# A change to a kernel

A Trainium2 kernel in Tile. Each change is traced through the code before it is run; then its result is given, and at the end why.

## The inputs

From the reference program:

~~~python
D_MODEL = 1024
BATCH = 1
SEQ = 1024
DEPTH = 1
CHUNK = 64
N_LEFT_CHUNKS = 8
BAND = (N_LEFT_CHUNKS + 1) * CHUNK
ATT_HEADS = 8
ATT_HEAD_DIM = 64
D_ATT = ATT_HEADS * ATT_HEAD_DIM
D_CONV = D_MODEL // 2
CONV_WIDTH = 3
MAX_REL = 128
N_REL = 2 * MAX_REL + 1
EPS = 1e-6
NEG_BIG = -1e30
IN_SIZES = (D_ATT, D_ATT, D_ATT, D_ATT, D_CONV, D_CONV, D_CONV, D_CONV, D_MODEL, D_MODEL)
IN_COLS = sum(IN_SIZES)
IN_SPLITS = tuple(int(s) for s in np.cumsum(IN_SIZES)[:-1])
N_MEM = 256
HEAD_DIM = 64
A_HEADS = 8
A_WIDTH = A_HEADS * HEAD_DIM
IDX_HEADS = 4
IDX_DIM = 64
TOPK_MAX = 256
B_HEADS = 4
B_VDIM = 2 * HEAD_DIM
B_WIDTH = B_HEADS * B_VDIM
MIX_WIDTH = A_WIDTH + B_WIDTH
IN_SIZES_2 = (A_WIDTH, HEAD_DIM, HEAD_DIM, IDX_HEADS * IDX_DIM, IDX_DIM, IDX_HEADS,
            2 * B_HEADS * HEAD_DIM, 2 * B_HEADS * HEAD_DIM, B_WIDTH)
IN_COLS_2 = sum(IN_SIZES_2)
X_HEADS = 4
X_HEAD_DIM = D_MODEL // X_HEADS
D_FF = 2816
CONV_W = 3
ROPE_THETA = 10000.0
Q_BLOCK = 128
def setup_inputs(seed=0):
    out = dict(first_inputs(seed))
    for name, value in second_inputs(seed + 1).items():
        if name != "x":
            out[name + "_2"] = value
    return out
def setup_inputs(seed=0):
    import zlib
    import numpy as np
    out = dict(_drawn_inputs(seed))
    spreads = {}
    factors = {'rel_bias': 6.65,
     'conv_b': 5.764,
     'g_mix_2': 2.784,
     'g_qa_2': 8.0,
     'g_ka_2': 8.0,
     'g_qb_2': 5.704,
     'g_kb_2': 5.765,
     'lam_k1_2': 8.0,
     'g_xattn_2': 8.0,
     'g_mem_2': 8.0,
     'g_xq_2': 8.0,
     'g_xk_2': 8.0,
     'g_ffn_2': 4.126,
     'conv_b_2': 5.611}
    for name, (base, spread) in spreads.items():
        noise = np.random.default_rng([zlib.crc32(name.encode()), seed]).standard_normal(out[name].shape)
        drawn = base * np.exp(spread * noise) if base else spread * noise
        out[name] = __import__('jax').numpy.asarray(drawn.astype(out[name].dtype))
    for name, factor in factors.items():
        out[name] = (out[name] * factor).astype(out[name].dtype)
    return out
~~~

## The kernel

This version passes the check below. Parts that the changes do not touch are left out, as marked.

~~~python
import math
from contextlib import ExitStack
from itertools import chain
import concourse.bass as bass
import concourse.tile as tile
from concourse import mybir
F32 = mybir.dt.float32
F32R = mybir.dt.float32r
I32 = mybir.dt.int32
BF16 = mybir.dt.bfloat16
U16 = mybir.dt.uint16
AF = mybir.ActivationFunctionType
OP = mybir.AluOpType
AX = mybir.AxisListType
PSUM = bass.MemoryType.PSUM
DRAM = bass.MemoryType.DRAM
EPS = 1e-6
NEG = -1e30
LOWEST = -1.0e38
BIG = 3.0e38
LAM_INIT = 0.8 - 0.6 * math.exp(-0.3 * 0)
GELU_C = math.sqrt(2.0 / math.pi)
GV = {}
_o = 0
for _n, _w in (("norm", 8), ("final", 8), ("mix", 8), ("xattn", 8), ("mem", 8), ("ffn", 8), ("cw1", 12), ("cb1", 4),
               ("cw2", 66), ("cb2", 22), ("xq", 2), ("xk", 2)):
    GV[_n] = _o
    _o += _w
NGV = _o
BV = {}
_o = 0
for _n, _w in (("qa", 64), ("ka", 64), ("qb", 64), ("kb", 64), ("fr", 32)):
    BV[_n] = _o
    _o += _w
NBV = _o
def weave(main, fill, rate):
    m = f = 0.0
    alive = True
    for c in main:
        m += c
        while alive and f < rate * m:
            c2 = next(fill, None)
            if c2 is None:
                alive = False
            else:
                f += c2
    return fill
def later(tc, gen, n):
    while True:
        p = tc.cur_priority
        tc.cur_priority = p + n
        c = next(gen, None)
        tc.cur_priority -= n
        if c is None:
            return
        yield c
def iweave(main, fill, rate):
    m = f = 0.0
    alive = True
    for c in main:
        m += c
        yield c
        while alive and f < rate * m:
            c2 = next(fill, None)
            if c2 is None:
                alive = False
            else:
                f += c2
                yield c2
def drain(*streams):
    for s in streams:
        for _ in s:
            pass
DEPTH = 2
ORDER = (4, 3, 5, 2, 6, 1, 7, 0)
LAG = 7
LAG2 = 7
GATE = 7
TURN = 2
SEL = range(3, 33, 3)
class Kernel:
    BUFS = {"U": 32, "P": 6, "PT": 4, "wr": 1, "wh": 2, "wl": 2, "st": 24, "st2": 2, "S": 2, "T": 2, "A": 1, "D": 1}
    PS = ("S", "T", "A", "D")
    def __init__(self, ctx, tc, I, out, stop=None):
        self.tc, self.nc, self.I, self.out, self.stop = tc, tc.nc, I, out, stop
        self.n = 0
        self.sb = ctx.enter_context(tc.tile_pool(name="sb", bufs=1))
        self.ps = ctx.enter_context(tc.tile_pool(name="ps", bufs=1, space=PSUM))
        self.dr = ctx.enter_context(tc.tile_pool(name="dr", bufs=1, space=DRAM))
        self.ptags = ["P"]
        self.pn = 0
        self.clock = self.hist_next = 0.0
        self.hist = []
    def t(self, tag, shape, dt=F32, name=None):
        self.n += 1
        pool = self.ps if tag in self.PS else self.sb
        return pool.tile(shape, dt, tag=tag, name=f"{name or tag}{self.n}", bufs=self.BUFS[tag])
    def big(self, tag, dt=F32):
        return self.t(tag, [128, 1024], dt)
    def st(self, n=32, dt=F32):
        return self.t("st", [128, 32], dt)[:, :n]
    def const(self, shape, dt=F32, name=None):
        self.n += 1
        return self.sb.tile(shape, dt, tag=f"c{self.n}", name=f"{name}{self.n}", bufs=1)
    def act(self, out, in_, f=AF.Copy, **kw):
        return self.nc.scalar.activation(out, in_, f, **kw)
    def tt(self, out, a, b, op):
        return self.nc.vector.tensor_tensor(out, a, b, op=op)
    def stt(self, out, a, s, b, op0, op1):
        return self.nc.vector.scalar_tensor_tensor(out, a, s, b, op0=op0, op1=op1)
    def ts(self, out, a, s1, s2, op0, op1=None, **kw):
        if op1 is None:
            return self.nc.vector.tensor_scalar(out, a, s1, None, op0=op0, **kw)
        return self.nc.vector.tensor_scalar(out, a, s1, s2, op0=op0, op1=op1, **kw)
    def split(self, hi, lo, src, scale=None):
        if scale is None:
            self.act(hi, src)
            self.tt(lo, src, hi.bitcast(F32), OP.subtract)
        else:
            self.act(hi, src, scale=scale)
            self.stt(lo, src, scale, hi.bitcast(F32), OP.mult, OP.subtract)
    def after(self, ins, gate):
        if gate is not None:
            self.tc.add_manual_dep(ins.ins, gate.ins.name,
                                   mybir.DependencyInfo(mybir.DependencyClass.Sync, mybir.DependencyReason.DATA),
                                   reason="load no earlier than its place")
    def load(self, x, ap, gate=None):
        self.after(self.nc.sync.dma_start(x, ap), gate)
        return x
    def ago(self, ns):
        for t, ins in reversed(self.hist):
            if t <= self.clock - ns:
                return ins
        return self.hist[0][1]
    def dspill(self, src):
        self.n += 1
        dt = self.dr.tile([128, 1024], F32, name=f"sp{self.n}", tag=f"sp{self.n}", bufs=1)
        self.nc.gpsimd.dma_start(dt, src)
        return dt
    pool_lo = False
    pre = {}
    def w(self, ap, tag="wr", gate=None):
        n = ap.shape[-1]
        raw = self.load(self.t(tag, [128, n]), ap, gate)
        hi = self.t("wh", [128, n], F32R)
        lo = self.t("wl", [128, n], F32R)
        self.act(hi, raw)
        if self.pool_lo:
            self.nc.gpsimd.tensor_tensor(lo, raw, hi.bitcast(F32), op=OP.subtract)
        else:
            self.tt(lo, raw, hi.bitcast(F32), OP.subtract)
        return hi, lo
    def mm(self, out, l, r, start, stop):
        self.last = self.nc.tensor.matmul(out, l, r, start=start, stop=stop, skip_group_check=True)
        self.clock += max(60.0, math.prod(r.shape[1:]) / (0.6 if l.dtype == F32 else 2.4))
        if self.clock > self.hist_next:
            self.hist.append((self.clock, self.last))
            self.hist_next = self.clock + 1000.0
        return self.last
    def mm3(self, out, lh, ll, rh, rl, start, stop):
        self.mm(out, lh, rh, start, False)
        self.mm(out, ll, rh, False, False)
        self.mm(out, lh, rl, False, stop)
    def dense(self, ps, w, x, half, wo=0, rot=0):
        wh, wl = w
        sl = slice(half * 512, half * 512 + 512)
        n = len(x)
        for k in range(n):
            kk = (k + rot) % n
            xh, xl = x[kk]
            c = wo + kk * 128
            self.mm3(ps, wh[:, c:c + 128], wl[:, c:c + 128], xh[:, sl], xl[:, sl], k == 0, k == n - 1)
    def dense_full(self, wap, x, w=None, wo=0, rot=0):
        if w is None:
            w = self.w(wap)
        ps = self.t("S", [128, 1024])
        for half in range(2):
            self.dense(ps[:, half * 512:half * 512 + 512], w, x, half, wo=wo, rot=rot)
        return ps
    def rsqrt(self, v, n):
        sh, y, g = self.st(n, I32), self.st(n), self.st(n)
        self.ts(sh, v.bitcast(I32), 1, None, OP.logical_shift_right)
        self.ts(y.bitcast(I32), sh, -1.0, float(0x5F3759DF), OP.mult, OP.add)
        for _ in range(3):
            self.stt(g, y, -0.5, y, OP.mult, OP.mult)
            self.tt(g, g, v, OP.mult)
            self.stt(y, g, 1.5, y, OP.add, OP.mult)
        return y
    def col_sums(self, acc, nt):
        ps = self.t("A", [128, 512])
        for j in range(nt):
            self.mm(ps[:, j:j + 1], acc[:, j * 128:j * 128 + 128], self.ones[:, 0:1], j == 0, j == nt - 1)
        return ps[:, :nt]
    def bcast(self, r, ps, n):
        for j in range(n):
            self.nc.tensor.transpose(ps[:, j * 128:j * 128 + 128], r[:, j:j + 1].to_broadcast([128, 128]), self.ident)
    def mean_rsqrt(self, ps, nt, inv):
        v = self.st(nt)
        self.ts(v, ps, inv, EPS, OP.mult, OP.add)
        return self.rsqrt(v, nt)
    def add_sq(self, acc, x, first, scale=None, pool=False):
        kw = {} if scale is None else {"scale": scale}
        if first:
            self.act(acc, x, AF.Square, **kw)
        else:
            sq = self.big("P")[:, :acc.shape[-1]]
            self.act(sq, x, AF.Square, **kw)
            if pool:
                self.nc.gpsimd.tensor_tensor(acc, acc, sq, op=OP.add)
            else:
                self.tt(acc, acc, sq, OP.add)
    def gv(self, name, k):
        return self.gvec[:, GV[name] + k:GV[name] + k + 1]
    def dump(self, tiles):
        for k, x in enumerate(tiles):
            self.nc.sync.dma_start(self.out[k], x)
        return True
    def dump_hl(self, pairs):
        for k, (hi, lo) in enumerate(pairs):
            x = self.big("P")
            self.tt(x, hi.bitcast(F32), lo.bitcast(F32), OP.add)
            self.nc.sync.dma_start(self.out[k], x)
        return True
    def setup(self):
        nc, I = self.nc, self.I
        self.gvec = self.const([128, NGV], name="gvec")
        nc.scalar.dma_start(self.gvec, I["gv"])
        bv = self.bvec = self.const([128, NBV], name="bvec")
        nc.scalar.dma_start(bv, I["bv"].to_broadcast([128, NBV]))
        self.posi = self.const([128, 8], I32, name="posi")
        nc.scalar.dma_start(self.posi, I["pos"])
        self.ident = self.const([128, 128], name="ident")
        nc.gpsimd.memset(self.ident, 0.0)
        nc.gpsimd.affine_select(self.ident, self.ident, pattern=[[-1, 128]], compare_op=OP.not_equal, fill=1.0,
                                base=0, channel_multiplier=1)
        self.ones = self.const([128, 1], name="ones")
        nc.gpsimd.memset(self.ones, 1.0)
        self.cs = self.const([128, 2, 8, 32], name="cs")
        self.neg = self.const([128, 1], name="neg")
        nc.gpsimd.memset(self.neg, NEG)
        self.junk = {"a": self.const([128, 1024], mybir.dt.int8, name="jka"),
                     "d": self.const([128, 1024], BF16, name="jkd")}
    def rope_base(self):
        pf = self.st(8)
        self.nc.vector.tensor_copy(pf, self.posi)
        v3 = lambda: self.big("PT")[:, :256].rearrange("p (t d) -> p t d", t=8)
        ang = v3()
        for t in range(8):
            self.ts(ang[:, t, :], self.bvec[:, BV["fr"]:BV["fr"] + 32], pf[:, t:t + 1], None, OP.mult)
        tp = 2.0 * math.pi
        c1 = 6.28125
        c2 = float.fromhex("0x1.fb4p-10")
        c3 = tp - c1 - c2
        for s, (q, add) in enumerate(((0.25, math.pi / 2), (0.0, 0.0))):
            kk, rr = v3(), v3()
            self.ts(kk, ang, 1.0 / tp, q, OP.mult, OP.add)
            self.ts(kk, kk, 12582912.0, 12582912.0, OP.add, OP.subtract)
            self.stt(rr, kk, -c1, ang, OP.mult, OP.add)
            self.stt(rr, kk, -c2, rr, OP.mult, OP.add)
            self.stt(rr, kk, -c3, rr, OP.mult, OP.add)
            if add:
                self.ts(rr, rr, add, None, OP.add)
            self.ts(rr, rr, 3.1415925, -3.1415925, OP.min, OP.max)
            self.act(self.cs[:, s], rr, AF.Sin)
# ... lines 265 to 288 left out
    def mem_kv(self, d):
        nc, rmk, gqk = self.nc, self.rmk, self.gqk
        self.kmem, self.vmem = [None] * 4, [None] * 4
        def project(which, h, ps):
            for kh in range(2):
                wh, wl = self.w(self.I["wkv"][which, h, kh])
                for tt in range(2):
                    o = ps[:, tt * 256:tt * 256 + 256]
                    sl = slice(tt * 128, tt * 128 + 128)
                    for k in range(4):
                        mh, ml = d[kh * 4 + k]
                        c = k * 256
                        f = kh == 0 and k == 0
                        self.mm3(o, mh[:, sl], ml[:, sl], wh[:, c:c + 256], wl[:, c:c + 256], f and tt == 0,
                                 kh == 1 and k == 3)
                yield 2600
        for h in range(4):
# ... lines 306 to 327 left out
            T = self.t("T", [128, 512])
# ... lines 329 to 338 left out
    def tok_group(self, wv, x, ncols, small=False, inner=False, then=None, mid=None):
# ... lines 340 to 350 left out
        for kh, tt in order:
# ... lines 352 to 355 left out
            for k in range(4):
                xh, xl = x[kh * 4 + k]
                c = k * ncols
                f = kh == 0 and k == 0
                self.mm3(o8[tt][:, :ncols], xh[:, sl], xl[:, sl], wh[:, c:c + ncols], wl[:, c:c + ncols],
                         f and tt % 2 == 0, kh == 1 and k == 3)
            if mid is not None and (kh, tt) in mid:
                mid[kh, tt]()
        if then is not None:
            self.pre = {kh: self.w(then(kh)) for kh in range(2)}
        return views
    def scores(self, S, w, q, khs, koff):
        n = 1 if w <= 512 else 2
        c = w // n
        v = S.rearrange("p (n x) -> p n x", n=2)[:, :n, :c]
        for b in range(n):
            for z, k in enumerate(khs):
                self.mm(v[:, b, :], q, k[:, koff + b * c:koff + b * c + c], z == 0, z == len(khs) - 1)
        return v, n, c
    def put_q(self, Q, src, cols, scale=None):
        for a in range(2):
            o, p = slice(64 * a, 64 * a + 64), slice(64 - 64 * a, 128 - 64 * a)
            if scale is None:
                self.act(Q[a][o, cols], src[o])
                self.tt(Q[a][p, cols], src[o], Q[a][o, cols].bitcast(F32), OP.subtract)
            else:
                self.act(Q[a][o, cols], src[o], scale=scale)
                self.stt(Q[a][p, cols], src[o], scale, Q[a][o, cols].bitcast(F32), OP.mult, OP.subtract)
    def move_q(self, Q, src, cols, scale=None):
        n = cols.stop - cols.start
        hi, dma = Q[0][:, cols], self.nc.sync.dma_start
        lo = self.big("PT")[:, :n].bitcast(F32R)
        self.split(hi, lo, src, scale)
        f = lambda x: x.bitcast(F32)
        dma(f(Q[1][0:64, cols]), f(hi[64:]))
        dma(f(Q[1][64:128, cols]), f(lo[64:]))
        dma(f(hi[64:]), f(lo[:64]))
    def put_k(self, K, src, cols):
        self.split(K[0][0][:, cols], K[0][1][:, cols], src)
        f = lambda x: x.bitcast(F32)
        for z in range(2):
            x, y = K[0][z][:, cols], K[1][z][:, cols]
            self.nc.sync.dma_start(f(y[0:64]), f(x[64:]))
            self.nc.sync.dma_start(f(y[64:]), f(x[64:]))
            self.nc.sync.dma_start(f(x[64:]), f(x[:64]))
    def soft(self, v, n, c, add, scale=None):
        tag = self.ptags[self.pn % len(self.ptags)]
        self.pn += 1
        P = self.big(tag)
# ... lines 405 to 414 left out
    def transposed(self, bl):
        T = self.t("T", [128, 512])
        for j, b in enumerate(bl):
            self.nc.tensor.transpose(T[:, j * 128:j * 128 + 128], b, self.ident)
        n = len(bl) * 128
        PT = self.t("PT", [128, 2, 512], F32R)
        self.split(PT[:, 0, :n], PT[:, 1, :n], T[:, :n])
        return PT
    def put_R(self, r):
        for half in range(2):
            ps = self.t("T", [128, 512])
            self.bcast(r[:, half * 4:half * 4 + 4], ps, 4)
            self.act(self.R[:, half * 512:half * 512 + 512], ps)
# ... lines 428 to 449 left out
    def v_heads(self, g, hn, small=False):
        V = [self.t("U", [128, 2, 4, 2, 64], F32R) for _ in range(4)]
        for t0, nt, ps in self.tok_group(lambda kh: self.I["wv1"][g, kh], hn, 256, small=small, inner=small):
            for t in range(t0, t0 + nt):
                d = V[t // 2][:, t % 2]
                self.split(d[:, :, 0], d[:, :, 1], ps[:, t - t0].rearrange("p (h d) -> p h d", h=4), scale=self.rx[:, t:t + 1])
        return V
    def times_R(self, ps, sl, tag="PT"):
        x = self.big(tag)[:, sl.start - sl.start:sl.stop - sl.start]
        self.tt(x, ps, self.R[:, sl], OP.mult)
        return x
    def qk_proj(self, pr, hn, res):
        Q = [self.big("U", F32R) for _ in range(2)]
# ... lines 463 to 469 left out
        K = [[self.big("U", F32R) for _ in range(2)] for _ in range(2)]
# ... lines 471 to 478 left out
    def qk_start(self, w, hn, res):
        Q = [self.big("U", F32R) for _ in range(2)]
        K = [[self.big("U", F32R) for _ in range(2)] for _ in range(2)]
# ... lines 482 to 509 left out
    def band_scores(self, h, g, Q, K, bias):
        Ps, rs, j0s = [], self.st(), []
        for u in range(2):
# ... lines 513 to 515 left out
            S = self.t("S", [128, 1024])
# ... lines 517 to 522 left out
    def band_out(self, h, g, V, at, Ps, rs, j0s):
# ... lines 524 to 533 left out
        O = self.t("A", [128, 512])
        first = True
        for b0 in range(0, len(blocks), 4):
            PT = self.transposed(blocks[b0:b0 + 4])
            od = order[b0:b0 + 4]
            b = 0
            while b < len(od):
                j, u = od[b]
                wide = 2 if b + 1 < len(od) and od[b + 1][0] == j else 1
                for s in range(2):
                    self.mm(O[:, u * 128:u * 128 + wide * 128], V[0][j // 2][:, j % 2, V[1]].rearrange("p s d -> p (s d)"),
# ... lines 545 to 554 left out
    def band_pair(self, pr, QK, V, at):
        Q, K = QK
        todo = [(a, g) for a in range(2) for g in range(4)]
        bias, prev = {}, None
        def get_bias(a):
            h = 2 * pr + a
            b = self.big("P")[:, :640]
            self.load(b, self.I["biasT"][h], self.ago(3000))
            self.nc.gpsimd.memset(b[0:64, 576:640], NEG)
            self.nc.gpsimd.memset(b[64:128, 0:64], NEG)
            bias[a] = b
        get_bias(0)
        for a, g in todo + [(None, None)]:
            cur = None
            if a is not None:
                cur = (a, g) + self.band_scores(2 * pr + a, g, Q[a], K[a], bias[a])
                if g == 1 and a == 0:
                    get_bias(1)
                yield 1000
# ... lines 574 to 577 left out
    def block1(self):
        I = self.I
# ... lines 580 to 588 left out
        V = {0: self.v_heads(0, hn, small=True)}
        V1 = [self.dspill(x.rearrange("p a b c d -> p (a b c d)").bitcast(F32)) for x in self.v_heads(1, hn)]
        def fill(p):
            if p:
                yield from self.z_gate(p - 1, hn, att, attg)
            if p < 3:
                yield from self.qk_proj(p + 1, hn, qk)
# ... lines 596 to 686 left out
    def rms1(self):
        v = self.v12 = self.st(24)
        self.ts(v[:, :8], self.col_sums(self.acc12[0], 8), 1.0 / 1024, EPS, OP.mult, OP.add)
        self.nc.vector.reciprocal(v[:, 16:24], v[:, :8])
    def rms2(self):
        v = self.v12
        self.r1 = self.const([128, 8], name="r1")
        self.r12 = self.const([128, 8], name="r12")
        self.stt(v[:, 8:16], self.col_sums(self.acc12[1], 8), 1.0 / 1024, v[:, 16:24], OP.mult, OP.mult)
        self.ts(v[:, 8:16], v[:, 8:16], EPS, None, OP.add)
        r = self.rsqrt(v[:, :16], 16)
        self.nc.vector.tensor_copy(self.r1, r[:, :8])
        self.tt(self.r12, r[:, :8], r[:, 8:], OP.mult)
# ... lines 700 to 713 left out
    def rope(self, ps, t0, nt, nh, tab, outs, norm=False, rq=None):
# ... lines 715 to 730 left out
        A = tab[:, 0, t0:t0 + nt][:, :, None, :].to_broadcast([128, nt, nh, 64])
        self.tt(a, raw, A, OP.mult)
        for z in range(2):
            d, e = slice(32 * z, 32 * z + 32), slice(32 - 32 * z, 64 - 32 * z)
            B = tab[:, 1, t0:t0 + nt, d][:, :, None, :].to_broadcast([128, nt, nh, 32])
            nc.gpsimd.tensor_tensor(b[..., d], raw[..., e], B, op=OP.mult)
        if norm and rq is None:
            self.tt(a, a, b, OP.add)
            for o, hs in outs:
# ... lines 740 to 744 left out
    def v_split(self, ps, t0, nt, dst):
        for t in range(nt):
            self.split(dst[:, t, 0], dst[:, t, 1], ps[:, t], scale=self.r12[:, t0 + t:t0 + t + 1])
    def mixer(self):
        nc, I = self.nc, self.I
# ... lines 750 to 763 left out
        KI = [self.big("U", F32R) for _ in range(2)]
        KA = [self.big("U", F32R) for _ in range(2)]
        VA = self.big("U", F32R)
        for t0, nt, ps in self.tok_group(lambda kh: I["w2b"][kh], hn2, 196, then=lambda kh: I["w2i"][kh], mid={(0, 7): self.rms1, (1, 1): self.rms2}):
# ... lines 768 to 770 left out
            for K, c, tab, nm in ((KI, 0, tab_i, False), (KA, 64, tab_k, True)):
                ko = self.big("P")[:, :256].rearrange("p (t h d) -> p t h d", t=4, h=1)
                self.rope(ps[:, :, c:c + 64], t0, nt, 1, tab, [(ko, slice(0, 1))], norm=nm)
                T = self.t("T", [128, 512])
# ... lines 775 to 781 left out
        QI = [self.big("U", F32R) for _ in range(4)]
        groups = [lambda kh, n=n, g=g: I[n][g, kh] for n in ("w2q", "w2k", "w2v", "w2a") for g in range(2)]
        for t0, nt, ps in self.tok_group(lambda kh: I["w2i"][kh], hn2, 256, then=groups[0]):
            qo = self.big("P")
            self.rope(ps, t0, nt, 4, tab_i, [(qo.rearrange("p (t h d) -> p t h d", t=4, h=4), slice(0, 4))])
            for pr in range(2):
                T = self.t("T", [128, 512])
# ... lines 789 to 800 left out
        def index():
            for i in range(7, 1, -1):
                w = (i + 1) * 128
                sc = self.SC[i]
                for h in range(4):
                    S = self.t("S", [128, 1024])
# ... lines 807 to 823 left out
        def some(n):
            for _ in range(n):
                if steps:
                    self.topk_step(steps.pop(0))
        rqb = [self.const([128, 8, 8], name="rqb") for _ in range(2)]
        rqa = [self.const([128, 8, 8], name="rqa") for _ in range(2)]
        QB, KB, QA, VB = {}, {}, {}, {}
# ... lines 831 to 863 left out
        def mask(i):
            if not um:
                um.append((self.t("U", [128, 2048], BF16), [0]))
            u, c = um[-1]
            w = (i + 1) * 128
            if c[0] + w > 2048:
                um.append((self.t("U", [128, 2048], BF16), [0]))
                u, c = um[-1]
            self.M[i] = u[:, c[0]:c[0] + w]
            c[0] += w
# ... lines 874 to 880 left out
        def select():
            while steps:
                some(1)
                yield 1
            for _ in fin:
                yield 1
# ... lines 887 to 894 left out
        OB = []
# ... lines 896 to 908 left out
        KA, VA = [], self.big("U", F32R)
# ... lines 910 to 913 left out
        OA = []
# ... lines 915 to 948 left out
        if self.stop == "h1":
            return self.dump(h1s)
        self.r3 = self.const([128, 16], name="r3")
        nc.vector.tensor_copy(self.r3[:, :8], self.mean_rsqrt(self.col_sums(acc, 8), 8, 1.0 / 1024))
        self.tt(self.r3[:, 8:], self.r3[:, :8], self.r3[:, :8], OP.mult)
    ACT_TILES = (5, 6, 7)
    def topk_init(self):
        nc = self.nc
        C = self.const([128, 6], I32, name="C")
        cnt = self.const([128, 6], name="cnt")
        lim = self.const([128, 6], name="lim")
        for i in range(2, 8):
            w = (i + 1) * 128
            nc.vector.memset(lim[:, i - 2:i - 1], w - 512.0 if i in self.ACT_TILES else w - 256.0)
        self.tk = C, cnt, lim
        nc.vector.memset(C, 0)
        self.counts(self.SC)
        F = self.st(6, I32)
        self.tt(F, cnt, lim, OP.is_gt)
        self.ts(F, F, -1.0, None, OP.mult)
        self.ts(C, F, 1 << 30, None, OP.bitwise_xor)
        for i in range(2, 8):
            if i not in self.ACT_TILES:
                w = (i + 1) * 128
                nc.vector.tensor_copy(self.SH[i].bitcast(U16), self.SC[i].bitcast(U16).rearrange("p (n z) -> p n z", z=2)[:, :, 1])
    def counts(self, SD):
        C, cnt, lim = self.tk
        for i in range(2, 8):
            w, j = (i + 1) * 128, i - 2
            if i in self.ACT_TILES:
                self.act(self.junk["a"][:, :w], self.SC[i], AF.Sign, scale=-1.0, bias=C[:, j:j + 1].bitcast(F32),
                         accum_out=cnt[:, j:j + 1])
            else:
                self.nc.vector.tensor_scalar(self.junk["d"][:, :w], SD[i], C[:, j:j + 1].bitcast(F32), None,
                                             op0=OP.is_lt, op1=OP.add, accum_out=cnt[:, j:j + 1])
    def topk_step(self, b):
        C, cnt, lim = self.tk
        self.counts(self.SH if b >= 16 else self.SC)
        acc, g = self.st(6, I32), self.st(6)
        self.tt(g, cnt, lim, OP.is_gt)
        self.ts(acc, g, float(1 << b), float(1 << b >> 1), OP.mult, OP.add)
        self.tt(C, C, acc, OP.bitwise_xor)
    def topk_final(self):
        nc = self.nc
        C = self.tk[0]
        for i in range(2, 8):
            w, j = (i + 1) * 128, i - 2
            x = self.SC[i]
            v = C[:, j:j + 1].bitcast(F32)
            st, si = self.st(), self.st(32, I32)
            e1 = self.big("P")[:, :w]
            cu = self.big("P")[:, :w]
            nc.vector.tensor_scalar(self.junk["d"][:, :w], x, v, None, op0=OP.is_gt, op1=OP.add, accum_out=st[:, 0:1])
            self.ts(st[:, 4:5], st[:, 0:1], -1.0, 256.0, OP.mult, OP.add)
            if i in self.ACT_TILES:
                self.ts(e1, x, v, BIG, OP.is_le, OP.mult)
                nc.vector.tensor_tensor_reduce(cu, e1, x, 1.0, BIG, OP.add, OP.min, st[:, 1:2])
                self.ts(st[:, 2:3], st[:, 0:1], 256.0, None, OP.is_ge)
                self.ts(si[:, 0:1], st[:, 2:3], -1.0, None, OP.mult)
                self.tt(si[:, 1:2], C[:, j:j + 1], st[:, 1:2].bitcast(I32), OP.bitwise_xor)
                self.tt(si[:, 1:2], si[:, 1:2], si[:, 0:1], OP.bitwise_and)
                self.tt(C[:, j:j + 1], C[:, j:j + 1], si[:, 1:2], OP.bitwise_xor)
            self.ts(e1, x, v, None, OP.is_equal)
            nc.vector.tensor_tensor_scan(cu, self.ones.to_broadcast([128, w]), e1, 0.0, OP.mult, OP.add)
            if i in self.ACT_TILES:
                self.stt(st[:, 4:5], cu[:, w - 1:w], st[:, 2:3], st[:, 4:5], OP.mult, OP.add)
            self.stt(e1, cu, st[:, 4:5], e1, OP.is_le, OP.mult)
            self.stt(e1, x, v, e1, OP.is_gt, OP.add)
            self.mask(i)
            self.act(self.M[i], e1, AF.Identity, scale=-NEG, bias=self.neg)
            yield 1
    def diff_prep(self, h, qd, kd):
        Q = [self.big("U", F32R) for _ in range(2)]
        K = [[self.big("U", F32R) for _ in range(2)] for _ in range(2)]
        for src, isq in ((qd, True), (kd, False)):
            x = self.load(self.big("U"), src, self.ago(6000))
            for half in range(2):
                T = self.t("T", [128, 512])
                for t in range(4):
                    c = (half * 4 + t) * 128
                    self.nc.tensor.transpose(T[:, t * 128:t * 128 + 128], x[:, c:c + 128], self.ident)
                cols = slice(half * 512, half * 512 + 512)
                if isq:
                    self.move_q(Q, T, cols)
                else:
                    self.put_k(K, T, cols)
        return Q, K
    def diff_scores(self, h, i, Q, K, rqb):
        nc = self.nc
        w = (i + 1) * 128
        es = []
        for m in range(2):
            S = self.t("S", [128, 1024])
            v, n, c = self.scores(S, w, Q[m][:, i * 128:i * 128 + 128], K[m], 0)
            hm = 2 * h + m
            es.append(self.soft(v, n, c, self.cm[:, 1024 - w:], scale=(rqb[0][:, i, hm:hm + 1], rqb[1][:, i, hm:hm + 1])))
        (e1, r1), (e2, r2) = es
        st = self.st()
        nc.vector.reciprocal(st[:, 0:1], r1)
        nc.vector.reciprocal(st[:, 1:2], r2)
        self.stt(st[:, 2:3], r1, self.nlam, st[:, 1:2], OP.mult, OP.mult)
        self.stt(e1[:, :w], e2[:, :w], st[:, 2:3], e1[:, :w], OP.mult, OP.add)
        return e1, st
    def diff_out(self, h, i, e1, st, VB, Y, ss):
        O = self.t("A", [128, 512])
        last = None
        for j0 in list(range(0, i + 1, 4)) + [None]:
            cur = None
            if j0 is not None:
                js = range(j0, min(j0 + 4, i + 1))
                T = self.t("T", [128, 512])
                for j in js:
                    c = (j % 4) * 128
                    self.nc.tensor.transpose(T[:, c:c + 128], e1[:, j * 128:j * 128 + 128], self.ident)
                PT = self.big("PT")
                n = len(js) * 128
                self.act(PT[:, :n], T[:, :n])
                cur = js, PT
                yield len(js) * 109
            if last is not None:
                js, PT = last
                for j in js:
                    c = (j % 4) * 256 + (h % 2) * 128
                    self.mm(O[:, :128], PT[:, (j % 4) * 128:(j % 4) * 128 + 128], VB[j // 4][:, c:c + 128], j == 0, j == i)
                yield len(js) * 218
            last = cur
        y = Y[:, i * 128:i * 128 + 128]
        self.act(y, O[:, :128], scale=st[:, 0:1])
        sq = self.t("st2", [128, 256])[:, :128]
        self.act(sq, y, AF.Square, accum_out=ss[:, i:i + 1])
    def diff_end(self, Y, ss):
        self.ts(ss, ss, 1.0 / 128, EPS, OP.mult, OP.add)
        r = self.rsqrt(ss, 8)
        self.ts(r, r, 1.0 - LAM_INIT, None, OP.mult)
        Y3 = Y.rearrange("p (t d) -> p t d", t=8)
        self.tt(Y3, Y3, r[:, :, None].to_broadcast([128, 8, 128]), OP.mult)
        return Y3
    def diff_turn(self, Y3, OB):
        hi, lo = self.big("U", F32R), self.big("U", F32R)
        for half in range(2):
            T = self.t("T", [128, 512])
            for t in range(4):
                self.nc.tensor.transpose(T[:, t * 128:t * 128 + 128], Y3[:, half * 4 + t], self.ident)
            cols = slice(half * 512, half * 512 + 512)
            self.split(hi[:, cols], lo[:, cols], T)
        OB.append((hi, lo))
    def diff(self, qk0, QB, KB, VB, rqb, OB, sel):
        from collections import deque
        qk, vb, heads, ahead, turn = {0: qk0}, {0: VB[0]}, {}, deque(), None
        n = 0
        for h, i in [(h, i) for h in range(4) for i in ORDER] + [(None, None)] * DEPTH:
            if h is not None:
                if i == ORDER[0]:
                    heads[h] = (self.big("U"), self.st(8))
                ahead.append((h, i) + self.diff_scores(h, i, *qk[h], rqb))
                n += 1
                if n in SEL:
                    next(sel, None)
                yield 1500
            if len(ahead) > DEPTH or h is None and ahead:
                ph, pi, e1, st = ahead.popleft()
                Y, ss = heads[ph]
                yield from self.diff_out(ph, pi, e1, st, vb[ph], Y, ss)
                if turn:
                    turn[0] -= 1
                    if turn[0] == 0:
                        self.diff_turn(turn[1], OB)
                if pi == ORDER[7]:
                    turn = [TURN, self.diff_end(Y, ss)]
            if i == ORDER[3] and h < 3:
                qk[h + 1] = self.diff_prep(h + 1, QB[h + 1], KB[h + 1])
                vb[h + 1] = vb[h] if h != 1 else [self.load(self.big("U"), VB[1][q], self.ago(6000)) for q in range(2)]
        self.diff_turn(turn[1], OB)
    def dsa_prep(self, i, QA):
        qx = self.big("U")[:, :512]
        for h2 in range(4):
            self.load(qx[:, h2 * 128:h2 * 128 + 128], QA[h2][:, i * 128:i * 128 + 128], self.ago(5000))
        T = self.t("T", [128, 512])
        for pr in range(4):
            self.nc.tensor.transpose(T[:, pr * 128:pr * 128 + 128], qx[:, pr * 128:pr * 128 + 128], self.ident)
        Qt = self.big("U", F32R)
        Q = [Qt[:, :512], Qt[:, 512:]]
        self.put_q(Q, T, slice(0, 512))
        return Q
    def dsa_scores(self, i, a, Q, KA, rqa, res):
        w = (i + 1) * 128
        Ps = []
        rs = self.st()
        for pr in range(4):
            h = 2 * pr + a
            S = self.t("S", [128, 1024])
            v, n, c = self.scores(S, w, Q[a][:, pr * 128:pr * 128 + 128], KA, 0)
            add = self.M[i] if i >= 2 else self.cm[:, 1024 - w:]
            P, r1 = self.soft(v, n, c, add, scale=(rqa[0][:, i, h:h + 1], rqa[1][:, i, h:h + 1]))
            self.nc.vector.reciprocal(rs[:, pr:pr + 1], r1)
            Ps.append(P)
            yield 2 * w / 2.4
        res[i, a] = (Ps, rs)
    def dsa_out(self, i, a, Ps, rs, VA, OA):
        O = self.t("A", [128, 512])
        last = None
        for j in range(i + 2):
            cur = None
            if j <= i:
                cur = j, self.transposed([P[:, j * 128:j * 128 + 128] for P in Ps])
                yield 436
            if last is not None:
                j, PT = last
                for s in range(2):
                    self.mm(O, VA[:, j * 128:j * 128 + 128], PT[:, s], j == 0 and s == 0, j == i and s == 1)
                yield 436
            last = cur
        R = self.t("T", [128, 512])
        self.bcast(rs, R, 4)
        o, p = slice(64 * a, 64 * a + 64), slice(64 - 64 * a, 128 - 64 * a)
        c2 = self.big("PT")[:, :512]
        self.act(c2[o], O[p])
        self.tt(c2[o], O[o], c2[o], OP.add)
        for pr in range(4):
            cc = slice(pr * 128, pr * 128 + 128)
            self.tt(OA[pr][o, i * 128:i * 128 + 128], c2[o, cc], R[o, cc], OP.mult)
    def dsa(self, QA, KA, VA, rqa, out, sel):
        OA = [self.big("U") for _ in range(4)]
        Q = {0: self.dsa_prep(0, QA)}
        res = {}
        prev = None
        for i, a in [(i, a) for i in range(8) for a in range(2)] + [(None, None)]:
            A = iter(()) if i is None else self.dsa_scores(i, a, Q[i], KA, rqa, res)
            B = iter(()) if prev is None else self.dsa_out(*prev, *res.pop(prev), VA, OA)
            if prev is None:
                yield from A
            else:
                rate = 1.0 if i is None else (prev[0] + 1) * 870 / ((i + 1) * 426)
                yield from iweave(A, B, rate)
                yield from B
            if a == 0 and i < 7:
                Q[i + 1] = self.dsa_prep(i + 1, QA)
                while len(self.M) < min(i + 2, 6):
                    next(sel)
            prev = None if i is None else (i, a)
        for pr in range(4):
            hi, lo = self.big("U", F32R), self.big("U", F32R)
            for half in range(2):
                cols = slice(half * 512, half * 512 + 512)
                self.split(hi[:, cols], lo[:, cols], OA[pr][:, cols])
            out.append((hi, lo))
    def cross_q(self, h, hn, res):
        q, sqs = [], []
        for c in range(2):
            hi, lo = self.big("U", F32R), self.big("U", F32R)
            sq = self.big("PT")
            w = self.w(self.I["wxq"][2 * h + c])
            for half in range(2):
                sl = slice(half * 512, half * 512 + 512)
                ps = self.t("DA"[half], [128, 512])
                self.dense(ps, w, hn, half)
                self.split(hi[:, sl], lo[:, sl], ps)
                self.act(sq[:, sl], ps, AF.Square)
                yield 5200
            q.append((hi, lo))
            sqs.append(sq)
        self.tt(sqs[0], sqs[0], sqs[1], OP.add)
        v = self.st(8)
        self.tt(v, self.col_sums(sqs[0], 8), self.r3[:, 8:], OP.mult)
        self.ts(v, v, 1.0 / 256, EPS, OP.mult, OP.add)
        r = self.rsqrt(v, 8)
        rr = self.const([128, 16], name="rr")
        self.stt(rr[:, 0:8], r, 1.0 / 16, self.r3[:, :8], OP.mult, OP.mult)
        self.ts(rr[:, 8:16], rr[:, 0:8], -1.0, None, OP.mult)
        res[h] = (q, rr)
        yield 500
    def cross_att(self, h, q, rr, out):
        km, vm = self.big("U", F32R), self.big("U", F32R)
        self.load(km.bitcast(F32), self.kmem[h], self.ago(8000))
        self.load(vm.bitcast(F32), self.vmem[h], self.ago(8000))
        km = km.rearrange("p (c s d) -> p c s d", c=2, s=2)
        vm = vm.rearrange("p (t s d) -> p t s d", t=2, s=2)
        o = [self.big("U") for _ in range(2)]
        for half in range(2):
            Pv = self.big("P").rearrange("p (i x) -> p i x", i=4)
            S = self.t("S", [128, 1024])
            st = self.st()
            for u in range(4):
                i = half * 4 + u
                isl = slice(i * 128, i * 128 + 128)
                for c in range(2):
                    qh, ql = q[c]
                    self.mm3(S[:, u * 256:u * 256 + 256], qh[:, isl], ql[:, isl], km[:, c, 0], km[:, c, 1],
                             c == 0 and u % 2 == 0, c == 1)
            self.nc.vector.reduce_max(st[:, 0:4], S.rearrange("p (i x) -> p i x", i=4), axis=AX.X)
            self.tt(st[:, 4:8], st[:, 0:4], rr[:, 8 + half * 4:12 + half * 4], OP.mult)
            for u in range(4):
                i = half * 4 + u
                self.act(Pv[:, u], S[:, u * 256:u * 256 + 256], AF.Exp, scale=rr[:, i:i + 1], bias=st[:, 4 + u:5 + u],
                         accum_out=st[:, 8 + u:9 + u])
            self.nc.vector.reciprocal(st[:, 12:16], st[:, 8:12])
            self.tt(Pv, Pv, st[:, 12:16][:, :, None].to_broadcast([128, 4, 256]), OP.mult)
            yield 2600
            PT = [self.transposed([Pv[:, u, t * 128:t * 128 + 128] for u in range(4)]) for t in range(2)]
            for c in range(2):
                O = self.t("T", [128, 512])
                for t in range(2):
                    self.mm3(O, vm[:, t, 0, c * 128:c * 128 + 128], vm[:, t, 1, c * 128:c * 128 + 128],
                             PT[t][:, 0], PT[t][:, 1], t == 0, t == 1)
                self.act(o[c][:, half * 512:half * 512 + 512], O)
            yield 3500
        out += o
    def cross(self):
        I = self.I
        qs, out = {}, []
        drain(self.cross_q(0, self.hn3, qs))
        for h in range(4):
            fill = self.cross_q(h + 1, self.hn3, qs) if h < 3 else iter(())
            drain(weave(self.cross_att(h, *qs[h], out), fill, 2.2))
            drain(fill)
        res = []
        for k in range(8):
            hi, lo = self.big("U", F32R), self.big("U", F32R)
            self.split(hi, lo, out[k])
            res.append((hi, lo))
        acc = self.big("PT")
        self.h2, self.hn4 = [], []
        for d in range(8):
            x = self.load(self.big("U"), self.h1[d], self.ago(8000))
            ps = self.dense_full(I["wxo"][d], res)
            self.tt(x, x, ps, OP.add)
            self.h2.append(x)
            hi, lo = self.big("U", F32R), self.big("U", F32R)
            self.split(hi, lo, x, scale=self.gv("ffn", d))
            self.hn4.append((hi, lo))
            self.add_sq(acc, x, d == 0)
        if self.stop == "h2":
            return self.dump(self.h2)
        r = self.mean_rsqrt(self.col_sums(acc, 8), 8, 1.0 / 1024)
        self.put_R(r)
    def ffn(self):
        nc, I = self.nc, self.I
        h2, hn, R = self.h2, self.hn4, self.R
        def up(f):
            cw = lambda j: self.gvec[:, GV["cw2"] + 22 * j + f:GV["cw2"] + 22 * j + f + 1]
            ps = self.dense_full(I["wf1"][f], hn)
            a = self.big("PT")
            self.tt(a, ps, R, OP.mult)
            t = self.big("P")
            self.act(t, a, AF.Identity, scale=cw(2), bias=self.gv("cb2", f))
            self.stt(t[:, 1:], a[:, :1023], cw(1), t[:, 1:], OP.mult, OP.add)
            self.stt(t[:, 2:], a[:, :1022], cw(0), t[:, 2:], OP.mult, OP.add)
            u = self.big("PT")
            self.act(u, t, AF.Square)
            self.ts(u, u, 0.044715, 1.0, OP.mult, OP.add)
            self.tt(u, u, t, OP.mult)
            self.act(u, u, AF.Tanh, scale=GELU_C)
            self.stt(t, u, 1.0, t, OP.add, OP.mult)
            self.tt(t, t, R, OP.mult)
            g = self.dense_full(I["wf1"][22 + f], hn)
            self.tt(t, t, g, OP.mult)
            hi, lo = self.big("U", F32R), self.big("U", F32R)
            self.split(hi, lo, t, scale=0.5)
            return hi, lo
        def down(c, fs):
            for q in range(2):
                w = self.w(I["wf2"][c, q])
                for dd in range(4):
                    ps = self.dense_full(None, fs, w=w, wo=dd * 256)
                    d = q * 4 + dd
                    self.tt(h2[d], h2[d], ps, OP.add)
                    if c == 10:
                        nc.sync.dma_start(self.out[d], h2[d])
        prev = None
        for c in range(11):
            fs = [up(2 * c), up(2 * c + 1)]
            if prev is not None:
                down(c - 1, prev)
            prev = fs
        down(10, prev)
def build(ctx, tc, I, out, stop=None):
    k = Kernel(ctx, tc, I, out, stop)
    k.setup()
    if stop == "rope":
        k.rope_base()
        k.nc.sync.dma_start(out[0, :, :512].rearrange("p (s t d) -> p s t d", s=2, t=8), k.cs)
        return
    if k.block1() or k.mixer() or k.cross():
        return
    k.ffn()
def pack_stat(w, per=1):
    import numpy as np
    K, M = w.shape
    a = w.reshape(K // 128, 128, M // (128 * per), per, 128).transpose(2, 1, 3, 0, 4)
    return np.ascontiguousarray(a).reshape(M // (128 * per), 128, -1)
def pack_mov(w, n=256):
    import numpy as np
    K, M = w.shape
    a = w.reshape(2, 4, 128, M // n, n).transpose(3, 0, 2, 1, 4)
    return np.ascontiguousarray(a).reshape(M // n, 2, 128, 4 * n)
FREQ = [1.0, 0.7498942017555237, 0.5623413324356079, 0.4216965138912201, 0.3162277638912201, 0.23713736236095428,
        0.17782793939113617, 0.1333521455526352, 0.10000000149011612, 0.07498941570520401, 0.05623412877321243,
        0.04216964915394783, 0.03162277862429619, 0.0237137358635664, 0.017782794311642647, 0.01333521492779255,
        0.009999999776482582, 0.007498942315578461, 0.005623413249850273, 0.0042169648222625256,
        0.003162277862429619, 0.0023713738191872835, 0.0017782794311642647, 0.0013335214462131262,
        0.0010000000474974513, 0.0007498941849917173, 0.000562341301701963, 0.00042169648804701865,
        0.0003162277862429619, 0.0002371373848291114, 0.00017782794020604342, 0.0001333521504420787]
def layout(inp):
    import numpy as np
    a = {n: np.asarray(v) for n, v in inp.items()}
    c = np.ascontiguousarray
    r = {}
    r["xT"] = c(a["x"][0].T).reshape(8, 128, 1024)
    r["memT"] = c(a["mem_2"][0].T).reshape(8, 128, 256)
    r["pos"] = c(a["positions_2"].reshape(8, 128).T)
    col = lambda v: v.reshape(-1, 128).T
    r["gv"] = c(np.concatenate([
        col(a["norm_g"][0]), col(a["final_norm_g"]), col(a["g_mix_2"][0]), col(a["g_xattn_2"][0]), col(a["g_mem_2"][0]),
        col(a["g_ffn_2"][0]), col(a["conv_w"][0].reshape(-1)), col(a["conv_b"][0]), col(a["conv_w_2"][0].reshape(-1)),
        col(a["conv_b_2"][0]), col(a["g_xq_2"][0]), col(a["g_xk_2"][0])], axis=1))
    r["bv"] = c(np.concatenate([a["g_qa_2"][0], a["g_ka_2"][0], a["g_qb_2"][0], a["g_kb_2"][0],
                                np.array(FREQ, np.float32)])[None])
    r["lv"] = c(np.concatenate([a["lam_q1_2"][0], a["lam_k1_2"][0], a["lam_q2_2"][0], a["lam_k2_2"][0]])[None])
    idx = np.clip(np.arange(128)[:, None] + 512 - np.arange(640)[None, :], -128, 128) + 128
    r["biasT"] = c(a["rel_bias"][0][:, idx])
    w = a["w_in"][0]
    r["w1"] = pack_stat(np.concatenate([w[:, :1024], w[:, 1536:]], axis=1))
    r["wv1"] = pack_mov(w[:, 1024:1536])
    r["wao"] = pack_stat(a["w_att_out"][0], 2)
    r["wco"] = pack_stat(a["w_conv_out"][0], 2)
    r["wo1"] = pack_stat(a["w_out"][0])
    r["wkv"] = np.stack([pack_mov(a["w_xk_2"][0]), pack_mov(a["w_xv_2"][0])])
    w = a["w_in_2"][0]
    r["w2b"] = pack_mov(np.concatenate([w[:, 896:960], w[:, 512:640], w[:, 960:964]], axis=1), 196)[0]
    r["w2i"] = pack_mov(w[:, 640:896])[0]
    r["w2q"] = pack_mov(w[:, 964:1476])
    r["w2k"] = pack_mov(w[:, 1476:1988])
    r["w2v"] = pack_mov(w[:, 1988:2500])
    r["w2a"] = pack_mov(w[:, 0:512])
    r["wo2"] = pack_stat(a["w_out_2"][0])
    r["wxq"] = pack_stat(a["w_xq_2"][0])
    r["wxo"] = pack_stat(a["w_xo_2"][0])
    r["wf1"] = pack_stat(a["w_ffn_in_2"][0])
    w = a["w_ffn_out_2"][0].reshape(11, 2, 128, 2, 4, 128).transpose(0, 3, 2, 4, 1, 5)
    r["wf2"] = c(w).reshape(11, 2, 128, 1024)
    return r
def kernel(**inputs):
    import numpy as _np
    import concourse.bacc as _bacc
    import concourse.tile as _tile
    from concourse.bass_utils import run_bass_kernel_spmd as _run
    nc = _bacc.Bacc("TRN2", target_bir_lowering=False, num_devices=1)
    arrays = {f"in_{n}": v for n, v in layout(inputs).items()}
    I = {n: nc.dram_tensor(f"in_{n}", arrays[f"in_{n}"].shape, mybir.dt.from_np(arrays[f"in_{n}"].dtype),
                           kind="ExternalInput").ap() for n in [k[3:] for k in arrays]}
    out = nc.dram_tensor("out_0", (8, 128, 1024), F32, kind="ExternalOutput").ap()
    with _tile.TileContext(nc) as tc, ExitStack() as ctx:
        build(ctx, tc, I, out)
    r = _run(nc, [arrays], core_ids=[0])
    got = r.results[0]["out_0"]
    return _np.ascontiguousarray(got.reshape(1024, 1024).T)[None]
~~~

## The check

Each version is built for the chip and then run in the instruction-level simulator with its race detector on. The run must end, and the outputs must be finite and agree with the reference within bounds. A version can fail by a data race, a semaphore race, a deadlock, NaN or inf, wrong values, a read of memory that it has not written, or a refusal by the build. The simulator fills memory that was never written with NaN and refuses most reads of bytes that still belong to an earlier tile. Tile gives a tile its slot at its first write; tiles of one tag take their slots in the order in which the code first writes them, while other ready work may be reordered; a deadlock over slots is found when the kernel is built. The race detector takes semaphore waits and drains, with what follows from them, as order. Queue order serves between TensorE's matmuls and transposes, except in the row-tile case below; on another engine it does not order a compute instruction's write after an earlier compute instruction's read, whatever the distance. It also counts as data races, when nothing orders them, two engines on one PSUM bank and 32-partition quadrant, reads included; two matmuls from different row tiles of one tiling mode into one bank and quadrant; and two Pool instructions in which different Q7 cores both read or both write the same 16 partitions, the cores being counted from each operand's start partition. A wait on an engine's compute instruction covers its earlier compute instructions. Most reads of SBUF or PSUM bytes last written under another tensor's name are refused, padding included.

## Change 1, to the kernel above

~~~diff
--- before.py
+++ after.py
@@ -72,7 +72,6 @@
         for _ in s:
             pass
 DEPTH = 2
-ORDER = (4, 3, 5, 2, 6, 1, 7, 0)
 LAG = 7
 LAG2 = 7
 GATE = 7
@@ -1096,9 +1095,9 @@
         from collections import deque
         qk, vb, heads, ahead, turn = {0: qk0}, {0: VB[0]}, {}, deque(), None
         n = 0
-        for h, i in [(h, i) for h in range(4) for i in ORDER] + [(None, None)] * DEPTH:
+        for h, i in [(h, i) for h in range(4) for i in range(8)] + [(None, None)] * DEPTH:
             if h is not None:
-                if i == ORDER[0]:
+                if i == 0:
                     heads[h] = (self.big("U"), self.st(8))
                 ahead.append((h, i) + self.diff_scores(h, i, *qk[h], rqb))
                 n += 1
@@ -1113,9 +1112,9 @@
                     turn[0] -= 1
                     if turn[0] == 0:
                         self.diff_turn(turn[1], OB)
-                if pi == ORDER[7]:
+                if pi == 7:
                     turn = [TURN, self.diff_end(Y, ss)]
-            if i == ORDER[3] and h < 3:
+            if i == 3 and h < 3:
                 qk[h + 1] = self.diff_prep(h + 1, QB[h + 1], KB[h + 1])
                 vb[h + 1] = vb[h] if h != 1 else [self.load(self.big("U"), VB[1][q], self.ago(6000)) for q in range(2)]
         self.diff_turn(turn[1], OB)
@@ -1323,6 +1322,8 @@
         down(10, prev)
 def build(ctx, tc, I, out, stop=None):
     k = Kernel(ctx, tc, I, out, stop)
+    E = mybir.EngineType
+    ctx.enter_context(tc.manual_schedule(engines={E.PE, E.Activation}))
     k.setup()
     if stop == "rope":
         k.rope_base()
~~~

### Trace

1. The diff, hunk by hunk.
   - `ORDER` is deleted. It is module level and touches no buffer.
   - In `diff`, the eight query tiles of a head now run 0..7. Tags P, U, st, S, T and A are used as before, and column `i` of `Y` and `ss` changes only in time.
   - `pi == 7` and `i == 3` replace `ORDER[7]` and `ORDER[3]`.
   - `build` enters `tc.manual_schedule(engines={E.PE, E.Activation})` before `setup`, so it covers every TensorE and ScalarE instruction of the kernel.

2. Does any printed line still read `ORDER`? The printed uses were the loop, `ORDER[0]`, `ORDER[7]` and `ORDER[3]`, and all are replaced. The omitted lines cannot be searched.

3. Does the new tile order break a head? First trip: `i == 0` makes `heads[h]`. Fourth position: `i == 3` runs `diff_prep`, the same position as `ORDER[3]`. Last position: `pi == 7` calls `diff_end` after `ss[:, 0]` to `ss[:, 7]` are all written. On the trailing `(None, None)` trips `i == 3` is False, as it should be. Tiles are allocated in the same sequence, and each `diff_out` accumulates `j == 0` to `j == i`. The values are unchanged.

4. What does the last hunk change? The name says that PE and Activation keep the order in which the code issues them, while DVE, Pool and the DMAs of `nc.sync` and `nc.gpsimd` stay free. Slots come from a free pool at first write. The question is therefore whether some tag has more live tiles in code order than it has slots, with the release depending on a later PE or ACT instruction.

5. P during `diff`: after `diff_scores` k the live tiles are e1 of k-2, k-1 and k, plus e2 of k, and a `topk_final` step adds `e1` and `cu`. That is at most 6 of 6 slots, so it fits. `soft` is partly left out, so any further use there is not counted.

6. PT during `cross_att` with `cross_q` as fill at rate 2.2: after main 2600 the fill runs two steps (10400), so `sqs[0]` lives. After 6100 it reaches 15600 and `sqs[1]` lives. The second half then needs two PT tiles from `transposed` before `col_sums`. The live count is 2 + 2 = 4 of 4, and the first half's pair is already read. This also fits.

7. U in `ffn`: `h2` 8, `hn4` 16, `prev` 4 and new `fs` 4 make 32 of 32. It fits exactly in code order.

8. U in the second loop of `cross`: `res` holds 8 pairs, 16 tiles, and each `dense_full(I["wxo"][d], res)` reads all of them, so none is free before the matmuls of d = 7. Each trip keeps three more: `x` (into `h2`) and `hi, lo` (into `hn4`).
   - d = 0: 16 + 3 = 19.
   - d = 4: 16 + 15 = 31.
   - d = 5: `x` takes the 32nd slot, and `hi` would be the 33rd, against `"U": 32`.
   - d = 7 would end at 40.

9. How could the unpinned schedule survive this? `x` of d = 5 has a slot, so `self.tt(x, x, ps, OP.add)` empties its S tile. The matmuls of d = 6 and 7 then fit in the two S slots and need only `res` and weights. Once they finish, 16 U slots return and `hi` of d = 5 can be written. That needs the weight conversions of d = 6 and 7 to overtake the split of d = 5.

10. Can they overtake now? The weight conversion in `w` is `self.act(hi, raw)`, on ScalarE. The first write of U tile `hi` in `self.split(hi, lo, x, scale=self.gv("ffn", d))` is `self.act(hi, src, scale=scale)`, also on ScalarE. In code order the split of d = 5 precedes the conversion of d = 6. Pinned, the cycle is:
    - the ACT split of d = 5 waits for a U slot;
    - that slot waits for the last reads of `res`, the PE matmuls of d = 7;
    - those stand behind the PE matmuls of d = 6, which wait for `wh`;
    - `wh` of d = 6 waits for the ACT queue, headed by the split of d = 5.

11. Does anything else release a U slot? `out` (8 tiles) was last read by the splits that made `res`, and `hn3` by `cross_q` of h = 3. Both lie outside the 31. `h2` and `hn4` are kept until `ffn`. The cycle does not open.

12. In `dsa`, four new P tiles meet four old ones while `soft` chooses its tag from `ptags`. Its later setting is left out, so no claim is made there.

13. Weighing: the reordering in `diff` is harmless, but pinning PE and Activation closes a cycle over U in `cross` at d = 5, independent of timing. Any earlier stall in unseen lines would be of the same class. The forecast is a slot deadlock reported when the kernel is built.

Verdict before the run: it deadlocks (chance of passing: 6 in 100).

### Result

The version deadlocked.

~~~text
DeadlockException: Deadlock detected!
Tile wr2890_16475 (needed by I-16476, InstDMACopy from kernel.py::127) is waiting for a slot of tag 'wr' of pool 'sb' (bufs=1); all of that tag's slots are held by wr2882_16410.
Tile U2878_16401 (needed by I-16403, InstActivation from kernel.py::105) is waiting for a slot of tag 'U' of pool 'sb' (bufs=32); all of that tag's slots are held by U2817_15987, U2818_15988, U2819_15991, U2820_15992, U2821_15995, U2822_15996, U2823_15999, U2824_16000, U2825_16003, U2826_16004, U2827_16007, U2828_16008, U2829_16011, U2830_16012, U2831_16015, U2832_16016, U2834_16020, U2839_16078, U2840_16079, U2841_16083, U2846_16141, U2847_16142, U2849_16148, U2854_16206, U2855_16207, U2857_16213, U2862_16271, U2863_16272, U2865_16278, U2870_16336, U2871_16337, U2873_16343.
If the tiles on a line above must be live at the same time, raise bufs= for their tag or give some of them another tag.
  line 1401, in kernel: with _tile.TileContext(nc) as tc, ExitStack() as ctx:
~~~

## Trying a fix

Steps 8 and 10 found this fault. U2878 is `hi` of d = 5. Its 32 holders are `res` (U2817 to U2832), fifteen tiles of d = 0 to 4, and `x` U2873. wr2882 belongs to d = 6, wr2890 to d = 7. The splits must follow the last read of `res`.

~~~diff
--- before.py
+++ after.py
@@ -1273,8 +1273,9 @@
             self.tt(x, x, ps, OP.add)
             self.h2.append(x)
+            self.add_sq(acc, x, d == 0)
+        for d in range(8):
             hi, lo = self.big("U", F32R), self.big("U", F32R)
-            self.split(hi, lo, x, scale=self.gv("ffn", d))
+            self.split(hi, lo, self.h2[d], scale=self.gv("ffn", d))
             self.hn4.append((hi, lo))
-            self.add_sq(acc, x, d == 0)
         if self.stop == "h2":
             return self.dump(self.h2)
~~~

Through the matmuls of d = 7, U holds `res` and `h2`, 16 + 8 = 24 of 32. The splits then need 16 more slots, which the 8 free ones and the 16 of `res` supply. No pinned instruction before the last matmul waits for them. `ffn` still peaks at exactly 8 + 16 + 4 + 4 = 32, in code order. A stall there, hidden until now, is the main risk; values are unchanged, so passing is likely. Chance of passing: 88 in 100.

The patched version passed the check.

The pass confirms that delaying the splits opens the slot cycle and that `ffn`, at exactly 32 U tiles, builds with both engines pinned; the patched version was not run on a chip. The patch cures the fault and keeps the whole change. It gives up the overlap of the `hi`, `lo` splits with the `wxo` matmuls. The statement that the splits must follow the last read of `res` was too strict: `res`, `h2` and the `hi`, `lo` of d = 0 to 3 make 16 + 8 + 8 = 32, so those four splits could have stayed in the loop. The new tile order in `diff` was not run alone, so it is not proven by itself.

## Why change 1 failed

The rule is that an engine held to code order must not reach a first write whose slot can be freed only by work that needs a later instruction of that same engine. It comes from the check's terms on slots and from the build's message. Before the change ScalarE was free, so the weight conversions of d = 6 and 7 could overtake the split of d = 5, and `"S": 2` held both products.

On a chip. The build stops while the instructions are being ordered, so no program exists and nothing reaches a chip.

The trace in hindsight. Steps 8 and 10 decided it: 16 + 15 + 1 = 32, then a ScalarE split ahead of the conversions that the matmuls of d = 6 and 7, and so the release of `res`, need. Two statements are false. Step 8 calls the loop over `d` the second loop of `cross`; it is the third, after the loops over `h` and `k`, and the counts of the step stand. Step 3 says "Tiles are allocated in the same sequence". The first `diff_out` of a head asked for two T and two PT tiles with i = 4, and asks for one of each with i = 0; each head totals 12 either way. Step 4 read the meaning of `manual_schedule` from its name, and the result bears it out. Steps 5 and 12 left `soft` open; the patched version passed with ScalarE pinned, so neither stalls. The same pass bears out step 7 for `ffn`.

To carry over. When a change pins an engine to code order, count each tag's live tiles in code order, and check whether any slot's release needs a later instruction of that same engine.
